# A change to a kernel

A Trainium2 kernel in raw Bass. Each change is traced through the code before it is run; then its result is given, and at the end why.

## The inputs

From the reference program:

~~~python
D_MODEL = 1024
BATCH = 1
SEQ = 2048
DEPTH = 1
HEAD_DIM = 64
N_HEADS_A = 8
N_KV_A = 2
N_HEADS_B = 8
D_A = N_HEADS_A * HEAD_DIM
D_KV_A = N_KV_A * HEAD_DIM
D_B = N_HEADS_B * HEAD_DIM
D_MIX = D_A + D_B
D_IN = D_A + 2 * D_KV_A + 3 * D_B
D_FF = 4 * D_MODEL
D_PLE = 256
GRID_W = 64
ROPE_THETA = 10000.0
ROPE_HALF = HEAD_DIM // 2
Q_BLOCK = 128
DILATED_PATTERNS = ((128, 1), (512, 4), (2048, 16))
N_BUCKETS = 32
MAX_DISTANCE = 1024
EPS = 1e-6
NEG_BIG = -1e30
kernel_name = "hymba_axial_gqa_dilated_swa_encoder_layer"
_drawn_inputs = setup_inputs
def setup_inputs(seed: int = 0) -> dict:
    key = jax.random.key(seed)
    ks = jax.random.split(key, 20)
    nrm = lambda k, shape, scale: jax.random.normal(k, shape, jnp.float32) * scale
    gain = lambda k, shape: 1.0 + 0.05 * jax.random.normal(k, shape, jnp.float32)
    return {
        "x": nrm(ks[0], (BATCH, SEQ, D_MODEL), 1.0),
        "p": nrm(ks[1], (DEPTH, BATCH, SEQ, D_PLE), 1.0),
        "w_in": nrm(ks[2], (DEPTH, D_MODEL, D_IN), D_MODEL ** -0.5),
        "g_attn_pre": gain(ks[3], (DEPTH, D_MODEL)),
        "g_q": gain(ks[4], (DEPTH, HEAD_DIM)),
        "g_k": gain(ks[5], (DEPTH, HEAD_DIM)),
        "g_out_a": gain(ks[6], (DEPTH, D_A)),
        "g_out_b": gain(ks[7], (DEPTH, D_B)),
        "w_out": nrm(ks[8], (DEPTH, D_MIX, D_MODEL), D_MIX ** -0.5),
        "g_attn_post": gain(ks[9], (DEPTH, D_MODEL)),
        "rel_bias": nrm(ks[10], (N_BUCKETS, N_HEADS_B), 0.5),
        "g_mlp_pre": gain(ks[11], (DEPTH, D_MODEL)),
        "w_ff1": nrm(ks[12], (DEPTH, D_MODEL, D_FF), D_MODEL ** -0.5),
        "w_ff2": nrm(ks[13], (DEPTH, D_FF, D_MODEL), D_FF ** -0.5),
        "g_mlp_post": gain(ks[14], (DEPTH, D_MODEL)),
        "g_ple": gain(ks[15], (DEPTH, D_MODEL)),
        "w_ple_gate": nrm(ks[16], (DEPTH, D_MODEL, D_MODEL), D_MODEL ** -0.5),
        "w_ple_proj": nrm(ks[17], (DEPTH, D_PLE, D_MODEL), D_PLE ** -0.5),
    }
def setup_inputs(seed=0):
    import zlib
    import numpy as np
    out = dict(_drawn_inputs(seed))
    spreads = {}
    factors = {'g_ple': 23.875}
    for name, (base, spread) in spreads.items():
        noise = np.random.default_rng([zlib.crc32(name.encode()), seed]).standard_normal(out[name].shape)
        drawn = base * np.exp(spread * noise) if base else spread * noise
        out[name] = __import__('jax').numpy.asarray(drawn.astype(out[name].dtype))
    for name, factor in factors.items():
        out[name] = (out[name] * factor).astype(out[name].dtype)
    return out
~~~

## The kernel

This version passes the check below. Parts that the changes do not touch are left out, as marked.

~~~python
import math
from contextlib import ExitStack
import numpy as np
import concourse.bass as bass
from concourse import mybir
from concourse.alu_op_type import AluOpType as ALU
F32 = mybir.dt.float32
F32R = mybir.dt.float32r
ACT = mybir.ActivationFunctionType
AXX = mybir.AxisListType.X
P = 128
D = 1024
S = 2048
HD = 64
NHA, NKV, NHB = 8, 2, 8
D_AB = 512
D_FF = 4096
KD = D // P
# ... lines 19 to 21 left out
RES = 4
SUB = S // RES
PAD = 16
EPS = 1e-6
NEG = -1e30
BANK = 512
# ... lines 28 to 37 left out
class Kit:
    def __init__(self, nc, ctx, phase):
        self.nc, self.ctx, self.phase = nc, ctx, phase
    def sb(self, name, shape, dt=F32, side=None):
        return self.ctx.enter_context(self.nc.sbuf_tensor(f"{self.phase}_{name}", shape, dt, side=side))
    def banks(self, n=8):
        return [self.ctx.enter_context(self.nc.psum_tensor(f"{self.phase}_bank{i}", [P, BANK], F32)) for i in range(n)]
    def sem(self, name):
        return self.ctx.enter_context(self.nc.semaphore(f"{self.phase}_{name}"))
    def sems(self, name, n):
        return [self.sem(f"{name}{i}") for i in range(n)]
class HeadInputs:
    NU = S // P
    VT = NU + RES * RES
    QK_DMAS, V_DMAS = 4, 1 + 2 * RES * (RES - 1)
# ... lines 53 to 55 left out
        self.q_in = k.sb("q_in", [P, self.NU, 2 * HD])
        self.k_in = k.sb("k_in", [P, self.NU, 2 * HD])
        self.v_in = k.sb("v_in", [P, self.VT, HD])
        self.t_near = k.sb("t_near", [P, TABLE_W - OWN_W])
        self.t_own = [k.sb(f"t_own{u}", [P, 7 * P]) for u in range(2)]
        self.qk_dma, self.v_dma, self.t_dma = k.sem("qk_dma"), k.sem("v_dma"), k.sem("t_dma")
    def load_qk(self, sp, h):
        for to, name in ((self.q_in, "qB"), (self.k_in, "kB")):
# ... lines 64 to 68 left out
    def load_v(self, sp, h):
        v_in, vB = self.v_in, self.scr["vB"]
# ... lines 71 to 81 left out
    def load_near(self, sp, h):
        a = self.scr["table"][bass.ds(h, 1), :, :]
        sp.dma_start(self.t_near[:].rearrange("p (v n) -> p v n", v=7),
                     bass.AP(a.tensor, a.offset + OWN_W + 2 * P - 1,
                             [[ROWS_W - 1, P], [P + 2 * PAD + P, 7], [1, P + 2 * PAD]])).then_inc(self.t_dma, 16)
# ... lines 87 to 112 left out
def project_phase(nc, x, w_in, g_pre, g_q, g_k, rope, ident_d, rel_bias, onehot, scr, step, ident):
# ... lines 114 to 125 left out
    with ExitStack() as ctx:
# ... lines 127 to 176 left out
        def _(sp):
# ... lines 178 to 180 left out
            sp.dma_start(ident[:], ident_d).then_inc(first_in, 16)
# ... lines 182 to 191 left out
            for row in (0, PAD + S):
                sp.dma_start(scr["vB"][row:row + PAD, :], zrow[:]).then_inc(pad_out, 16)
# ... lines 194 to 234 left out
        def _(pool):
# ... lines 236 to 247 left out
            with pool.Fori(0, NBLK // 2) as it:
                for c in range(2 * NCH):
# ... lines 250 to 260 left out
                    pool.tensor_tensor(w_sp[1][:, half, :], w_raw[:, slot, :], w_sp[0][:, half, :].bitcast(F32),
                                       ALU.subtract).then_inc(w_lo, 1)
        @block.tensor
        def _(pe):
            def turn(nb, t):
                pe.wait_ge(xn_done, nb * TT + t + 1)
                for half in range(2):
                    if not (isinstance(nb, int) and t == 0):
                        pe.wait_ge(lo_done, (nb * TT + t) * 2 + half - 1)
                    for j in range(4):
                        kk = 4 * half + j
                        mm = pe.transpose(tp[half][:, j * P:(j + 1) * P], xn[:, t % 2, kk * P:(kk + 1) * P], ident[:])
                    mm.then_inc(tp_done, 1)
# ... lines 274 to 277 left out
            with pe.Fori(0, NBLK // 2) as it:
                for u in range(2):
                    b = it * 2 + u
                    for i in range(NCH):
# ... lines 282 to 286 left out
                        first, last = k0 == 0, k0 + n_k == KD
# ... lines 288 to 313 left out
        def _(act):
# ... lines 315 to 319 left out
            def hi_part(nb, t, par):
                for half in range(2):
                    act.wait_ge(tp_done, (nb * TT + t) * 2 + half + 1)
                    act.activation(xT[par][0][:, 4 * half:4 * half + 4, t * P:(t + 1) * P],
                                   tp[half][:].rearrange("p (k n) -> p k n", k=4), ACT.Copy).then_inc(hi_done, 1)
# ... lines 325 to 329 left out
            with act.Fori(0, NBLK // 2) as it:
                for u in range(2):
                    b = it * 2 + u
                    for i in range(NCH):
# ... lines 334 to 369 left out
                        if i in BIAS_AT:
# ... lines 371 to 373 left out
                            act.activation(vec[:, j, :], bias_bank[j][0:NHB, 0:BIAS_W], ACT.Copy).then_inc(vec_done, 1)
# ... lines 375 to 379 left out
        def _(ve):
# ... lines 381 to 391 left out
            def lo_part(nb, t, par):
                for half in range(2):
                    at = (slice(None), slice(4 * half, 4 * half + 4), slice(t * P, (t + 1) * P))
                    ve.wait_ge(hi_done, (nb * TT + t) * 2 + half + 1)
                    ve.tensor_tensor(xT[par][1][at], tp[half][:].rearrange("p (k n) -> p k n", k=4),
                                     xT[par][0][at].bitcast(F32), ALU.subtract).then_inc(lo_done, 1)
# ... lines 398 to 420 left out
            def rotated(b, which, t):
                n, src, dst = ((NHA, qs, qo), (NKV, ks, ko))[which]
# ... lines 423 to 476 left out
def mixer_a_phase(nc, scr, step, ident, heads, w_ff2, w_late):
    NT = S // P
    G = NHA // NKV
    NC = 2 * G
    NR = 4
    with ExitStack() as ctx:
# ... lines 483 to 485 left out
        kT = [[k.sb(f"kT{g}{h}", [P, S], F32R) for h in range(2)] for g in range(NKV)]
        v_hl = k.sb("v_hl", [P, NT, NKV, 2 * HD], F32R)
        q_in = k.sb("q_in", [P, NHA * 2 * HD])
        qT = [k.sb(f"qT{g}", [P, G, P], F32R) for g in range(NKV)]
        prob = [k.sb(f"prob{u}", [P, G, S]) for u in range(2)]
        pT = [k.sb(f"pT{h}", [P, NR, BANK], F32R) for h in range(2)]
        oT = k.sb("oT", [P, 2, BANK])
# ... lines 493 to 502 left out
        rden = k.sb("rden", [P, G])
        factor = k.sb("factor", [P, 2, 2, G])
        score = ctx.enter_context(nc.psum_tensor("mixa_score", [P, 4 * BANK], F32))
        turned = [ctx.enter_context(nc.psum_tensor(f"mixa_turned{i}", [P, BANK], F32)) for i in range(2)]
        out_acc = [ctx.enter_context(nc.psum_tensor(f"mixa_out_acc{i}", [P, BANK], F32)) for i in range(2)]
        turn_banks = [turned[0][:], turned[1][:]] + [score[:, i * BANK:(i + 1) * BANK] for i in range(4)]
        k_in, v_dma, q_dma = k.sems("k_in", NT // 8), k.sem("v_dma"), k.sem("q_dma")
        wt_in, wt_done, wt_out = k.sem("wt_in"), k.sem("wt_done"), k.sem("wt_out")
        kt_done, kt_hi, kt_lo = k.sem("kt_done"), k.sem("kt_hi"), k.sem("kt_lo")
        v_hi, v_lo = k.sem("v_hi"), k.sem("v_lo")
# ... lines 513 to 516 left out
        o_done, fold_done, half_done, y_done = (k.sem(n) for n in ("o_done", "fold_done", "half_done", "y_done"))
        y_out = k.sems("y_out", 2)
        rows_out = k.sem("rows_out")
        set_done = k.sem("set_done")
# ... lines 521 to 532 left out
        def _(sp):
# ... lines 534 to 538 left out
            for j in range(NT // 4):
                sp.dma_start(k_raw[:, 4 * j:4 * j + 4, :], scr["kA"][j * BT:(j + 1) * BT, :].rearrange(
                    "(j p) c -> p j c", p=P)).then_inc(k_in[j // 2], 16)
            sp.dma_start(v_raw[:], scr["vA"].rearrange("(j p) c -> p j c", p=P)).then_inc(v_dma, 16)
            sp.wait_ge(qt_done, 2)
            load_q(slice(P, 2 * P))
            def store(g, row, count):
                sp.wait_ge(y_done, count)
                sp.dma_start(scr["yA"][row, g * G * HD:(g + 1) * G * HD], y_st[:, g, :]).then_inc(y_out[g], 16)
# ... lines 548 to 607 left out
            sp.wait_ge(y_out[0], 16 * (NT + 1))
            sp.wait_ge(y_out[1], 16 * (NT + 2))
            sp.wait_ge(q_dma, 32 * (NT + 2))
        @block.gpsimd
        def _(pool):
            pool.memset(pT[0][:, 2:4, :].bitcast(F32), 0.0).then_inc(set_done, 1)
            pool.memset(pT[1][:, 2:4, :].bitcast(F32), 0.0).then_inc(set_done, 1)
            pool.memset(heads.v_in[:, heads.NU:, :], 0.0)
            pool.memset(factor[:], 0.0).then_inc(set_done, 1)
            pool.memset(y_half[:], 0.0).then_inc(set_done, 1)
# ... lines 618 to 623 left out
            def merged(U, w):
                pool.wait_ge(exp_done, U * NC + NC)
                pool.wait_ge(row_done, U * 2 + 1)
                pool.tensor_tensor(below[:], nrow[:].unsqueeze(1).broadcast_to([P, 2, G]), nmax[:, w, :, :],
                                   ALU.subtract).then_inc(merge, 1)
# ... lines 629 to 635 left out
            def summed(count, slot, stored, step_at):
# ... lines 637 to 640 left out
                pool.wait_ge(y_out[slot], stored)
                pool.tensor_tensor(y_st[:, slot, :].rearrange("p (h d) -> p h d", h=G), parts[:, :, 0, :],
                                   parts[:, :, 1, :], ALU.add).then_inc(y_done, 1)
            def query_split(V, g):
# ... lines 645 to 650 left out
                pool.tensor_tensor(lower, q_raw[HD:P, :], lower.bitcast(F32), ALU.subtract).then_inc(qt_lo, 1)
                pool.wait_ge(qt_lo, V * 2)
            def block_sums(n, w):
                b11, b12, b21, b22, both, other = block_of
                if w == 0:
                    pool.wait_ge(wt_in, n * 64 + 64)
                    pool.tensor_tensor(both, b11, b22, ALU.add).then_inc(wt_done, 1)
                    pool.tensor_tensor(other, b12, b22, ALU.subtract).then_inc(wt_done, 1)
                else:
# ... lines 660 to 662 left out
                    pool.tensor_tensor(b11, b21, b11, ALU.subtract).then_inc(wt_done, 1)
# ... lines 664 to 697 left out
        def _(pe):
# ... lines 699 to 705 left out
            def scores(V, g, c):
                half, h = c // G, c % G
                if c == 0:
                    pe.wait_ge(qt_lo, 1 if isinstance(V, int) else V * 2)
# ... lines 710 to 730 left out
            def fold_out(count, half):
                pe.wait_ge(o_done, count)
# ... lines 733 to 738 left out
            for n in range(2 * NT // 4):
                g, j0 = n % 2, 4 * (n // 2)
                if n % 4 == 0:
                    pe.wait_ge(k_in[n // 4], 32)
# ... lines 743 to 752 left out
            pe.wait_ge(v_lo, 1)
            pe.wait_ge(set_done, 4)
# ... lines 755 to 783 left out
        def _(act):
            def query_hi(V, g, bank):
                act.wait_ge(qt_done, V + 1)
                act.activation(qT[g][:].rearrange("p h n -> p (h n)"), bank[:], ACT.Copy).then_inc(qt_raw, 1)
            def query_out(V, bank):
                act.wait_ge(qt_done, V + 1)
                act.wait_ge(qt_lo, V * 2 - 2)
                act.activation(q_raw, bank[:], ACT.Copy).then_inc(qt_raw, 1)
# ... lines 792 to 798 left out
            def sums_out(U, half):
                act.wait_ge(pv_done, U * NT + (half + 1) * NT // 2 + 4)
                act.activation(oT[:, half, :], out_acc[half][:], ACT.Copy).then_inc(o_done, 1)
            query_hi(0, 0, out_acc[0])
            query_hi(1, 1, out_acc[1])
            for n in range(2 * NT // 4):
                act.wait_ge(kt_done, n + 1)
                act.activation(kT[n % 2][0][:, (n // 2) * BANK:(n // 2 + 1) * BANK], turn_banks[n % 6], ACT.Copy
                               ).then_inc(kt_hi, 1)
            for c in range(NC - 1):
                exponential(0, 0, c)
                if c == G:
                    act.wait_ge(v_dma, 16)
                    act.activation(v_hl[:, :, :, 0:HD], v_raw[:].rearrange("p j (g d) -> p j g d", g=NKV), ACT.Copy
                                   ).then_inc(v_hi, 1)
            with act.Fori(0, NT) as it:
                for w in range(2):
                    U = it * 2 + w
                    for s in range(NT):
                        act.wait_ge(t_done, U * NT + s + 1)
                        act.wait_ge(pv_done, U * NT + s + 1)
                        act.activation(pT[0][:, s % NR, :], turned[s % 2][:], ACT.Copy).then_inc(hi_done, 1)
# ... lines 821 to 828 left out
                        if s == 7:
                            query_out(U + 2, out_acc[1])
# ... lines 831 to 834 left out
        def _(ve):
            def query_lo(V, g, bank):
                ve.wait_ge(qt_raw, V + 1)
                lower = qT[g][HD:P, :, :].rearrange("p h n -> p (h n)")
                ve.tensor_tensor(lower, bank[HD:P, :], lower.bitcast(F32), ALU.subtract).then_inc(qt_lo, 1)
            def maximum(V, par, c):
                ve.wait_ge(sc_done, V * NC + c + 1)
                ve.tensor_reduce(nmax[:, par, c // G, c % G:c % G + 1], score[:, 2 * (c % 2) * BANK:
                                                                             2 * (c % 2 + 1) * BANK],
                                 AXX, ALU.max, negate=True).then_inc(nm_done, 1)
            def output(count, slot, half):
                ve.wait_ge(fold_done, count)
                ve.tensor_tensor(y_half[:, half, :].rearrange("p (h d) -> p h d", h=G),
                                 out_acc[half][:].rearrange("p (h d) -> p h d", h=G),
                                 factor[:, slot, half, :].unsqueeze(2).broadcast_to([P, G, 2 * HD]), ALU.mult
                                 ).then_inc(half_done, 1)
            query_lo(0, 0, out_acc[0])
            query_lo(1, 1, out_acc[1])
            for n in range(2 * NT // 4):
                at = slice((n // 2) * BANK, (n // 2 + 1) * BANK)
                ve.wait_ge(kt_hi, n + 1)
                ve.tensor_tensor(kT[n % 2][1][:, at], turn_banks[n % 6], kT[n % 2][0][:, at].bitcast(F32),
                                 ALU.subtract).then_inc(kt_lo, 1)
            for c in range(NC):
                maximum(0, 0, c)
            ve.wait_ge(v_hi, 1)
            ve.tensor_tensor(v_hl[:, :, :, HD:2 * HD], v_raw[:].rearrange("p j (g d) -> p j g d", g=NKV),
                             v_hl[:, :, :, 0:HD].bitcast(F32), ALU.subtract).then_inc(v_lo, 1)
            with ve.Fori(0, NT) as it:
                for w in range(2):
                    U = it * 2 + w
                    for s in range(NT):
                        ve.wait_ge(hi_done, U * NT + s + 1)
                        ve.tensor_tensor(pT[1][:, s % NR, :], turned[s % 2][:], pT[0][:, s % NR, :].bitcast(F32),
                                         ALU.subtract).then_inc(lo_done, 1)
# ... lines 870 to 874 left out
                        if s == 5:
                            output(U * 2 + 1, 1 - w, 1)
                            ve.wait_ge(merge, U * MERGE + 3)
                            ve.reciprocal(rden[:], dsum[:]).then_inc(row_done, 1)
                        if s == 13:
                            ve.wait_ge(merge, U * MERGE + 4)
                            ve.wait_ge(y_done, U + 1)
                            output(U * 2 + 2, w, 0)
            output(4 * NT + 1, 1, 1)
def mixer_b_phase(nc, scr, step, ident, heads, feed, consts):
    NU = 16
    NK = 8
    VT = heads.VT
    WIDE = P + 2 * PAD
    SW = S + 2 * PAD
    SLOTS = 4
    with ExitStack() as ctx:
        k = Kit(nc, ctx, "mixb")
        q_in, k_in, v_in, t_near, t_own = heads.q_in, heads.k_in, heads.v_in, heads.t_near, heads.t_own
        kT = [[k.sb(f"kT{u}{h}", [P, SW], F32R) for h in range(2)] for u in range(2)]
        qT = [k.sb(f"qT{u}", [P, S], F32R) for u in range(2)]
        v_hl = [k.sb(f"v_hl{u}", [P, VT, 2 * HD], F32R) for u in range(2)]
        t_oth = [k.sb(f"t_oth{u}", [P, 6, P]) for u in range(2)]
        t_end = [k.sb(f"t_end{u}", [P, 3, RES, P]) for u in range(2)]
        prob = k.sb("prob", [P, SLOTS, 2 * BANK])
        pT = k.sb("pT", [P, 2, NK, 2, P], F32R)
        pre = k.sb("pre", [P, 2, BANK])
        pmax = k.sb("pmax", [P, SLOTS, 3])
        nmax = k.sb("nmax", [P, SLOTS])
        den = k.sb("den", [P, SLOTS])
        rden = k.sb("rden", [P, SLOTS])
        oT = k.sb("oT", [P, 2, 2 * P])
        y_part = k.sb("y_part", [P, 2, 2, 2 * P])
        y_st = k.sb("y_st", [P, 2, 4, HD])
# ... lines 909 to 915 stand in the diff
        pre_done, pre_raw, pre_hi, pre_lo, v_hi, v_lo = (k.sem(n) for n in ("pre_done", "pre_raw", "pre_hi", "pre_lo",
                                                                            "v_hi", "v_lo"))
        sc_done, add_done, nm_done, exp_done = (k.sem(n) for n in ("sc_done", "add_done", "nm_done", "exp_done"))
        t_done, hi_done, lo_done, pv_done = (k.sem(n) for n in ("t_done", "hi_done", "lo_done", "pv_done"))
        o_done, fold_done, y_done = (k.sem(n) for n in ("o_done", "fold_done", "y_done"))
        y_ready = k.sem("y_ready")
        y_out = k.sems("y_out", 2)
# ... lines 923 to 928 stand in the diff
        @block.sync
        def _(sp):
            def load_next(h, nxt):
                sp.wait_ge(pre_done, h * PRE + PRE)
                heads.load_qk(sp, nxt)
                sp.wait_ge(v_lo, h + 1)
                heads.load_v(sp, nxt)
# ... lines 936 to 940 left out
            def store(h, c):
                sp.wait_ge(y_ready, h * 16 + (4 * c + 7))
                a = scr["yB"][4 * c * P:4 * (c + 1) * P, bass.ds(h * HD, HD)]
                sp.dma_start(bass.AP(a.tensor, a.offset, [[D_AB, P], [P * D_AB, 4], [1, HD]]),
                             y_st[:, c % 2, :, :]).then_inc(y_out[c % 2], 16)
# ... lines 946 to 960 left out
            sp.wait_ge(y_out[0], 32 * NHB)
            sp.wait_ge(y_out[1], 32 * NHB - 16)
# ... lines 963 to 966 left out
            for s in y_out:
                sp.wait_ge(s, 32 * NHB + 16)
            sp.wait_ge(feed.const_in, feed.CONSTS)
            for s in feed.out_dma:
                sp.wait_ge(s, 32)
            sp.wait_ge(t_dma, 32 * (NHB + 1))
            sp.wait_ge(qk_dma, 16 * QK_DMAS * (NHB + 1))
# ... lines 974 to 992 stand in the diff
                    pool.tensor_copy(t_oth[par][:, 3 * i:3 * i + 3, :], near[:, v:v + 3, PAD:PAD + P]
                                     ).then_inc(t_done_pool, 1)
                sided = lambda e, r: t_end[par][:, e, r, PAD:P - PAD].rearrange("p (x s n) -> p x s n", s=2, n=PAD)
                for r in range(RES):
                    for x, z in ((0, r), (r + 1, RES)):
                        if x == z:
                            continue
                        v, to = 3 - r + x, x - (x > r)
                        a = near[:, v:v + z - x, 0:PAD]
                        both = bass.AP(a.tensor, a.offset, [[TABLE_W - OWN_W, P], [WIDE, z - x], [P + PAD, 2], [1, PAD]])
                        pool.tensor_copy(sided(1, r)[:, to:to + z - x, :, :], both).then_inc(t_done_pool, 1)
# ... lines 1004 to 1010 stand in the diff
                raw = pre[:, m % 2, :]
                pool.wait_ge(pre_raw, (h - 1) * PRE + (m + 1))
                pool.sem_inc(step, 1)
                at = slice(PAD * (m >= 4) + m % 4 * BANK, PAD * (m >= 4) + (m % 4 + 1) * BANK)
                hi = (qT[par] if m < 4 else kT[par][0])[:, at]
                pool.tensor_scalar(hi, raw, 1.0, 0.0, ALU.mult, ALU.add).then_inc(pre_hi, 1)
                pool.wait_ge(pre_hi, h * PRE + m + 1)
                if m < 4:
                    low = qT[par][HD:P, at]
                    pool.tensor_tensor(low, raw[HD:P, :], low.bitcast(F32), ALU.subtract).then_inc(pre_lo, 1)
                    pool.wait_ge(pre_lo, h * PRE + m + 1)
                else:
                    pool.tensor_tensor(kT[par][1][:, at], raw, hi.bitcast(F32), ALU.subtract).then_inc(pre_lo, 1)
            def split_values(h, par):
                pool.wait_ge(v_dma, h * (16 * V_DMAS) + 16 * V_DMAS)
                pool.sem_inc(step, 1)
                pool.tensor_scalar(v_hl[par][:, :, 0:HD], v_in[:], 1.0, 0.0, ALU.mult, ALU.add).then_inc(v_hi, 1)
                pool.wait_ge(v_hi, h + 1)
                pool.tensor_tensor(v_hl[par][:, :, HD:2 * HD], v_in[:], v_hl[par][:, :, 0:HD].bitcast(F32), ALU.subtract
                                   ).then_inc(v_lo, 1)
            def summed(h, e):
                pool.wait_ge(y_done, h * NU + (2 * e + 4))
                pool.sem_inc(step, 1)
                both = y_part[:, e % 2, :, :]
                pool.tensor_tensor(both[:, :, 0:P], both[:, :, 0:P], both[:, :, P:2 * P], ALU.add).then_inc(y_ready, 1)
                pool.wait_ge(y_ready, h * 16 + (2 * e + 4))
                if e % 2 == 0:
                    pool.wait_ge(y_out[e // 2 % 2], h * 32 + (e // 4 * 16 + 16))
# ... lines 1039 to 1044 stand in the diff
                    summed(h - 1, 7)
                    for m in range(PRE):
                        split_pre(h + 1, 1 - par, m)
                        if m % 2 == 1:
                            summed(h, m // 2)
                    split_values(h + 1, 1 - par)
                    summed(h, 4)
                    pool.wait_ge(t_dma, h * 32 + 64)
# ... lines 1053 to 1055 left out
                    summed(h, 5)
                    summed(h, 6)
            summed(NHB - 1, 7)
        def others(r):
            return [x for x in range(RES) if x != r]
        @block.tensor
        def _(pe):
# ... lines 1063 to 1075 stand in the diff
                if not (isinstance(N, int) and N < 2):
                    pe.wait_ge(add_done, N * 3 - 3)
                sc = score[n % 2]
                q = qT[par][:, n * P:(n + 1) * P]
                for part in range(2):
                    kt = kT[par][part]
                    main = kt[:, PAD:PAD + S].rearrange("p (r m) -> p r m", r=RES)
# ... lines 1083 to 1085 left out
                at = BANK + PAD
                runs = [x for x in ((0, r), (r + 1, RES)) if x[1] > x[0]]
                for a, z in runs:
                    for part in range(2):
                        t = kT[par][part][:, a * SUB + b * P:a * SUB + b * P + WIDE]
# ... lines 1091 to 1094 left out
            def turn(N, n):
                pe.wait_ge(exp_done, N + 1)
                for half in range(2):
                    if not (isinstance(N, int) and N == 0):
                        pe.wait_ge(lo_done, N * 2 + half - 1)
                    for j in range(0 if half else first_tile(n), 4):
                        c = 4 * half + j
                        mm = pe.transpose(turned[half][:, j * P:(j + 1) * P], prob[:, n % SLOTS, c * P:(c + 1) * P],
                                          ident[:])
                    mm.then_inc(t_done, 1)
            def values(N, h, par, n):
# ... lines 1106 to 1110 left out
                pe.wait_ge(y_done, N + 1)
                if 2 <= n < 2 + PRE:
                    pe.wait_ge(pre_raw, h * PRE + (n - 1))
                for c, vt in enumerate(tiles, c0):
                    mm = pe.matmul(out_acc[n % 2][:, 0:2 * P], v_hl[par][:, vt, :],
                                   pT[:, n % 2, c, :, :].rearrange("p h n -> p (h n)"), start=c == c0, stop=c == NK - 1)
                mm.then_inc(pv_done, 1)
            def fold_out(count, n):
                pe.wait_ge(o_done, count)
                for part in range(2):
# ... lines 1121 to 1134 stand in the diff
                    for n in range(NU):
                        N = h * NU + n
                        if n < NU - 2:
                            scores(N + 2, par, n + 2)
                        else:
                            if n == NU - 2:
                                pe.wait_ge(pre_lo, h * PRE + 2 * PRE)
                                pe.wait_ge(v_lo, h + 2)
                            scores(N + 2, 1 - par, n + 2 - NU)
                        if 2 <= n < 2 + PRE:
                            pe.wait_ge(y_done, N + 1)
                            prepare(h + 1, n - 2)
                        turn(N + 1, (n + 1) % NU)
                        fold_out(N + 1, n - 1)
                        values(N, h, par, n)
# ... lines 1150 to 1167 stand in the diff
                act.activation(p, p, ACT.Exp, bias=nmax[:, n % SLOTS:n % SLOTS + 1],
                               accum_out=den[:, n % SLOTS:n % SLOTS + 1]).then_inc(exp_done, 1)
            def turned_hi(N, n):
                for half in range(2):
                    act.wait_ge(t_done, N * 2 + half + 1)
                    j = 0 if half else first_tile(n)
                    act.activation(pT[:, n % 2, 4 * half + j:4 * half + 4, 0, :],
                                   turned[half][:, j * P:].rearrange("p (c n) -> p c n", n=P), ACT.Copy
                                   ).then_inc(hi_done, 1)
# ... lines 1177 to 1186 stand in the diff
                for par in range(2):
                    h = it * 2 + par
                    for n in range(NU):
                        N = h * NU + n
                        if 2 <= n < 2 + PRE:
                            pre_out(h + 1, n - 2)
                        turned_hi(N + 1, n + 1)
                        exponential(N + 2, n + 2)
# ... lines 1195 to 1214 stand in the diff
                sc, slot = score[n % 2], n % SLOTS
                c0, own = first_tile(n), first_own(n)
                wide = sc[:, BANK + PAD:2 * BANK - PAD].rearrange("p (x n) -> p x n", n=WIDE)
                e = sc[:, BANK:BANK + PAD]
                ends = bass.AP(e.tensor, e.offset, [[2 * BANK, P], [WIDE, RES], [1, 2 * PAD]])
                at_oth, at_end = BANK, BANK + 3 * P
                parts = ((prob[:, slot, c0 * P:BANK], sc[:, c0 * P:BANK],
                          t_own[par][:, (3 - b + own) * P:(7 - b + own - c0) * P]),
                         (prob[:, slot, at_oth:at_end].rearrange("p (x n) -> p x n", n=P), wide[:, :, PAD:PAD + P],
                          t_oth[par][:, 3 - r:6 - r, :]),
                         (prob[:, slot, at_end:].rearrange("p (x n) -> p x n", n=2 * PAD), ends,
                          t_end[par][:, edge, r, :].rearrange("p (x n) -> p x n", n=2 * PAD)))
# ... lines 1227 to 1233 left out
            def turned_lo(N, n):
                for half in range(2):
# ... lines 1236 to 1238 left out
                    ve.tensor_tensor(at[:, :, 1, :], turned[half][:, j * P:].rearrange("p (c n) -> p c n", n=P),
                                     at[:, :, 0, :].bitcast(F32), ALU.subtract).then_inc(lo_done, 1)
            def sums_of_two(N, n):
                at = slice(n % SLOTS - 1, n % SLOTS + 1)
                ve.wait_ge(exp_done, N + 1)
                ve.reciprocal(rden[:, at], den[:, at])
            def output(count, n):
# ... lines 1246 to 1259 stand in the diff
                    for n in range(NU):
                        N = h * NU + n
                        if n < NU - 2:
                            add_bias(N + 2, par, n + 2)
                        else:
                            if n == NU - 2:
                                ve.wait_ge(t_done_pool, h * T_COPIES + 2 * T_COPIES)
                            add_bias(N + 2, 1 - par, n + 2 - NU)
                        if n % 2 == 1:
                            ve.wait_ge(y_ready, h * 16 + (n // 2 * 2 + 1))
# ... lines 1270 to 1274 left out
def feed_phase(nc, x, w_ff2, w_tail, pT_d, scr, out, step, ident, feed):
# ... lines 1276 to 1290 left out
    before = lambda i: max([k for k in same(i) if k < i], default=max(same(i)) - NA)
# ... lines 1292 to 1310 left out
    with ExitStack() as ctx:
# ... lines 1312 to 1340 left out
        ple_done, ple_kept, prod_done, o_done = (k.sem(n) for n in ("ple_done", "ple_kept", "prod_done", "o_done"))
# ... lines 1342 to 1371 left out
        def _(sp):
# ... lines 1373 to 1401 left out
            def store_out(b, t):
                sp.wait_ge(o_done, b * 8 + (4 + t) + 3)
# ... lines 1404 to 1456 left out
        def _(pool):
            pool.sem_inc(c_lo, NCOMB)
            pool.sem_inc(o_done, 2)
# ... lines 1460 to 1466 left out
            def low(slot):
                pool.tensor_tensor(w_sp[slot][:, 1, :], w_raw[:, slot, :], w_sp[slot][:, 0, :].bitcast(F32),
                                   ALU.subtract).then_inc(w_lo, 1)
# ... lines 1470 to 1489 left out
        def _(pe):
            def turn(i, t):
                pe.wait_ge(xn_done, i + 1)
                for half in range(2):
                    if not (isinstance(i, int) and i == 0):
                        pe.wait_ge(lo_done, i * 2 + half - 1)
                    for j in range(4):
                        kk = 4 * half + j
                        mm = pe.transpose(tp[half][:, j * P:(j + 1) * P], xn[:, t % 2, kk * P:(kk + 1) * P], ident[:])
                    mm.then_inc(tp_done, 1)
            def chunk(C, slot, ready, kind, b, what, xs, end=False):
# ... lines 1501 to 1541 left out
                src = {"ple": pT}.get(kind, xs)
                freed = lambda t: dve_at(b) + (NA * (GROUPS - 1) + read_by(NP - 1 - t // 2, t % 2))
                first, last = pair == 0, pair == 3 or kind == "ple"
                for t in range(TT):
                    dst = fb[t % 2][:] if kind == "ple" else acc[t][:]
# ... lines 1547 to 1570 left out
            def first_out(t, n):
                dst = acc[2 * (t % 2) + n][:]
# ... lines 1573 to 1649 left out
        def _(act):
# ... lines 1651 to 1653 left out
            def kept(q):
                act.wait_ge(ple_done, (NBLK - 1) * 8 + q + 1)
                act.activation(kept_at(q), fb[q % 2][:], ACT.Copy).then_inc(ple_kept, 1)
# ... lines 1657 to 1690 left out
            def to_total(count, n, t, bank):
                act.wait_ge(acc_done, count)
                act.activation(total[:, t, n * BANK:(n + 1) * BANK], acc[bank][:], ACT.Copy).then_inc(ev_act, 1)
# ... lines 1694 to 1727 left out
            def body(b, u, end=False):
                def weight_hi(i):
# ... lines 1730 to 1732 left out
                    act.activation(w_sp[slot][:, 0, :], w_raw[:, slot, :], ACT.Copy).then_inc(w_hi_ff, 1)
                def mixed_hi(g, m):
                    act.wait_ge(s_step, step_at(b, g, m))
                    act.activation(mixed(0, m), sums[:], ACT.Copy).then_inc(c_hi, 1)
                def hidden_hi(g, j):
# ... lines 1738 to 1740 left out
                    if g == 0 and m < 2:
                        act.wait_ge(o_done, b * 8 + 2)
# ... lines 1743 to 1747 left out
                    act.activation(plain(0, half, m), part(m, half, half), ACT.Copy).then_inc(c_hi, 1)
                for i, c in enumerate(FF):
# ... lines 1750 to 1763 left out
                    if i == P_AT:
                        act.wait_ge(y_dma, b * 144 + (16 if end else 32 * TT + 16))
                        act.wait_ge(acc_done, acc_at(b) + (2 * NP * (GROUPS - 1) + 2))
                        act.activation(flat(0, 0, 1), y_in[:], ACT.Copy).then_inc(p_hi, 1)
# ... lines 1768 to 1801 left out
        def _(ve):
# ... lines 1803 to 1867 left out
            def body(b, u, end=False):
                def plain_lo(g, m, half):
                    ve.wait_ge(c_hi, comb_at(b, g) - NCOMB + ((P_OF if half else A_AT)(m) + 1))
                    ve.tensor_tensor(plain(1, half, m), part(m, half, half), plain(0, half, m).bitcast(F32), ALU.subtract).then_inc(c_lo, 1)
                def mixed_lo(g, m):
                    ve.wait_ge(c_hi, comb_at(b, g) - NCOMB + (S_OF(m) + 1))
                    ve.tensor_tensor(mixed(1, m), sums[:], mixed(0, m).bitcast(F32), ALU.subtract).then_inc(c_lo, 1)
                def mix(g, m):
# ... lines 1876 to 1882 left out
                    ve.tensor_tensor(sums[:, 4, :], a21, a11, ALU.subtract).then_inc(s_step, 1)
# ... lines 1884 to 1929 left out
                def outputs(n):
                    for t in range(TT):
# ... lines 1932 to 1943 left out
                        ve.tensor_tensor(total[at], fs[:, t % 2, :], (res if end else total)[at], ALU.add
                                         ).then_inc(o_done, 1)
# ... lines 1946 to 2016 left out
def layer(nc, rel_bias, onehot, x, w_in, rope, ident_d, w_ff2, w_tail, g_out, g_mlp_pre, g_ple,
# ... lines 2018 to 2021 left out
    scr = {n: nc.dram_tensor(f"scr_{n}", shape, F32, kind="Internal").ap() for n, shape in shapes.items()}
    NF1 = D_FF * D // (P * FeedInputs.CW)
    assert NSPLIT == w_tail.shape[0] - NF1
    with nc.semaphore("step") as step, ExitStack() as ctx:
        whole = Kit(nc, ctx, "layer")
        ident = whole.sb("ident", [P, P])
# ... lines 2028 to 2050 left out
~~~

## The check

Each version is built for the chip and then run in the instruction-level simulator with its race detector on. The run must end, and the outputs must be finite and agree with the reference within bounds. A version can fail by a data race, a semaphore race, a deadlock, NaN or inf, wrong values, a read of memory that it has not written, or a refusal by the build. The simulator fills memory that was never written with NaN and refuses most reads of bytes that still belong to an earlier tile.

## Change 1, to the kernel above

~~~diff
--- before.py
+++ after.py
@@ -909,7 +909,6 @@
         score = [ctx.enter_context(nc.psum_tensor(f"mixb_score{i}", [P, 2 * BANK], F32)) for i in range(2)]
         turned = [ctx.enter_context(nc.psum_tensor(f"mixb_turned{i}", [P, BANK], F32)) for i in range(2)]
         out_acc = [ctx.enter_context(nc.psum_tensor(f"mixb_out_acc{i}", [P, BANK], F32)) for i in range(2)]
-        pre_banks = [out_acc[0][:], out_acc[1][:]] + [score[i // 2][:, i % 2 * BANK:(i % 2 + 1) * BANK] for i in range(4)]
         set_done = k.sem("set_done")
         qk_dma, v_dma, t_dma = heads.qk_dma, heads.v_dma, heads.t_dma
         t_done_pool = k.sem("t_done_pool")
@@ -923,6 +922,8 @@
         QK_DMAS, V_DMAS = heads.QK_DMAS, heads.V_DMAS
         T_COPIES = 2 + 6 * (RES - 1)
         PRE = 8
+        ENTRY = (0, 4, 5, 6, 7, 1, 2, 3)
+        entry_bank = [score[i % 2][:, BANK:] if i in (2, 3) else out_acc[i % 2][:] for i in range(PRE)]
         block = ctx.enter_context(nc.Block())
         first_tile = lambda n: int(n % RES in (0, RES - 1))
         first_own = lambda n: int(n % RES == RES - 1)
@@ -974,19 +975,11 @@
             sp.wait_ge(v_dma, 16 * V_DMAS * (NHB + 1))
         @block.gpsimd
         def _(pool):
-            for u in range(2):
+            def padding(u):
                 for h in range(2):
                     pool.memset(kT[u][h][:, 0:PAD].bitcast(F32), 0.0)
                     pool.memset(kT[u][h][:, PAD + S:SW].bitcast(F32), 0.0).then_inc(set_done, 1)
                 pool.memset(t_end[u][:], NEG).then_inc(set_done, 1)
-            for s in y_out:
-                pool.sem_inc(s, 16)
-            pool.memset(oT[:, 1, :], 0.0).then_inc(set_done, 1)
-            pool.memset(rden[:, SLOTS - 1:SLOTS], 0.0).then_inc(set_done, 1)
-            pool.memset(y_part[:, 1, :, :], 0.0).then_inc(set_done, 1)
-            pool.sem_inc(o_done, 1)
-            pool.sem_inc(y_done, 1)
-            pool.sem_inc(y_ready, 1)
             def tables(par):
                 near = t_near[:].rearrange("p (v n) -> p v n", v=7)
                 for i, v in enumerate((0, 4)):
@@ -1004,7 +997,8 @@
                         pool.tensor_copy(sided(0, r)[:, to:to + z - x, 1, :], near[:, v:v + z - x, PAD + P:WIDE]
                                          ).then_inc(t_done_pool, 1)
                         pool.tensor_copy(sided(2, r)[:, to:to + z - x, 0, :], a).then_inc(t_done_pool, 1)
-            pool.wait_ge(set_done, 9)
+            padding(0)
+            pool.wait_ge(set_done, 3)
             pool.wait_ge(t_dma, 32)
             tables(0)
             def split_pre(h, par, m):
@@ -1039,6 +1033,17 @@
                 pool.sem_inc(step, 1)
                 pool.tensor_tensor(y_st[:, e // 2 % 2, e % 2 * 2:e % 2 * 2 + 2, :], both[:, :, 0:HD], both[:, :, HD:P],
                                    ALU.add).then_inc(y_ready, 1)
+            split_values(0, 0)
+            padding(1)
+            for s in y_out:
+                pool.sem_inc(s, 16)
+            pool.memset(oT[:, 1, :], 0.0).then_inc(set_done, 1)
+            pool.memset(rden[:, SLOTS - 1:SLOTS], 0.0).then_inc(set_done, 1)
+            pool.memset(y_part[:, 1, :, :], 0.0).then_inc(set_done, 1)
+            pool.wait_ge(set_done, 9)
+            pool.sem_inc(o_done, 1)
+            pool.sem_inc(y_done, 1)
+            pool.sem_inc(y_ready, 1)
             with pool.Fori(0, NHB // 2) as it:
                 for par in range(2):
                     h = it * 2 + par
@@ -1063,13 +1068,17 @@
             def prepare(h, m):
                 if m == 0:
                     pe.wait_ge(qk_dma, h * (16 * QK_DMAS) + 16 * QK_DMAS)
-                first = isinstance(h, int)
-                if first and m >= 6:
-                    pe.wait_ge(pre_lo, m - 5)
                 src = q_in if m < 4 else k_in
                 for j in range(4):
-                    mm = pe.transpose(pre_banks[m % (6 if first else 2)][:, j * P:(j + 1) * P],
-                                      src[:, 4 * (m % 4) + j, :], ident[:])
+                    mm = pe.transpose(out_acc[m % 2][:, j * P:(j + 1) * P], src[:, 4 * (m % 4) + j, :], ident[:])
+                mm.then_inc(pre_done, 1)
+            def enter(i):
+                m = ENTRY[i]
+                if i >= 4:
+                    pe.wait_ge(pre_lo, (1, 2, 5, 6)[i - 4])
+                src = q_in if m < 4 else k_in
+                for j in range(4):
+                    mm = pe.transpose(entry_bank[i][:, j * P:(j + 1) * P], src[:, 4 * (m % 4) + j, :], ident[:])
                 mm.then_inc(pre_done, 1)
             def scores(N, par, n):
                 r, b = n // RES, n % RES
@@ -1121,14 +1130,19 @@
                     mm = pe.transpose(out_acc[n % 2][:, part * P:(part + 1) * P], oT[:, n % 2, part * P:(part + 1) * P],
                                       ident[:])
                 mm.then_inc(fold_done, 1)
-            for m in range(PRE):
-                prepare(0, m)
-            pe.wait_ge(set_done, 9)
-            pe.wait_ge(pre_lo, PRE)
+            pe.wait_ge(qk_dma, 16 * QK_DMAS)
+            for i in range(5):
+                enter(i)
+            pe.wait_ge(set_done, 3)
+            pe.wait_ge(pre_lo, 5)
             scores(0, 0, 0)
             scores(1, 0, 1)
+            for i in range(5, PRE):
+                enter(i)
+            turn(0, 0)
+            pe.wait_ge(pre_lo, PRE)
             pe.wait_ge(v_lo, 1)
-            turn(0, 0)
+            pe.wait_ge(set_done, 9)
             with pe.Fori(0, NHB // 2) as it:
                 for par in range(2):
                     h = it * 2 + par
@@ -1150,18 +1164,16 @@
             fold_out(NHB * NU + 1, NU - 1)
         @block.scalar
         def _(act):
-            def pre_hi_part(h, par, m):
-                act.wait_ge(pre_done, h * PRE + m + 1)
-                dst = qT[par][:, m * BANK:(m + 1) * BANK] if m < 4 else kT[par][0][:, PAD + (m - 4) * BANK:
-                                                                               PAD + (m - 3) * BANK]
-                act.activation(dst, pre_banks[m % 6], ACT.Copy).then_inc(pre_hi, 1)
+            def entry_hi(i):
+                m = ENTRY[i]
+                act.wait_ge(pre_done, i + 1)
+                dst = qT[0][:, m * BANK:(m + 1) * BANK] if m < 4 else kT[0][0][:, PAD + (m - 4) * BANK:
+                                                                           PAD + (m - 3) * BANK]
+                act.activation(dst, entry_bank[i], ACT.Copy).then_inc(pre_hi, 1)
             def pre_out(h, m):
                 act.wait_ge(pre_done, h * PRE + m + 1)
                 act.wait_ge(pre_lo, h * PRE + m - 1)
                 act.activation(pre[:, m % 2, :], out_acc[m % 2][:], ACT.Copy).then_inc(pre_raw, 1)
-            def value_hi(h, par):
-                act.wait_ge(v_dma, h * (16 * V_DMAS) + 16 * V_DMAS)
-                act.activation(v_hl[par][:, :, 0:HD], v_in[:], ACT.Copy).then_inc(v_hi, 1)
             def exponential(N, n):
                 act.wait_ge(nm_done, N + 1)
                 p = prob[:, n % SLOTS, first_tile(n) * P:]
@@ -1177,10 +1189,11 @@
             def sums_out(N, n):
                 act.wait_ge(pv_done, N + 1)
                 act.activation(oT[:, n % 2, :], out_acc[n % 2][:, 0:2 * P], ACT.Copy).then_inc(o_done, 1)
-            for m in range(PRE):
-                pre_hi_part(0, 0, m)
+            for i in range(6):
+                entry_hi(i)
             exponential(0, 0)
-            value_hi(0, 0)
+            entry_hi(6)
+            entry_hi(7)
             exponential(1, 1)
             turned_hi(0, 0)
             with act.Fori(0, NHB // 2) as it:
@@ -1195,20 +1208,17 @@
                         sums_out(N, n)
         @block.vector
         def _(ve):
-            def pre_lo_part(h, par, m):
-                ve.wait_ge(pre_hi, h * PRE + m + 1)
+            def entry_lo(i):
+                m = ENTRY[i]
+                ve.wait_ge(pre_hi, i + 1)
                 if m < 4:
                     at = slice(m * BANK, (m + 1) * BANK)
-                    low = qT[par][HD:P, at]
-                    ve.tensor_tensor(low, pre_banks[m % 6][HD:P, :], low.bitcast(F32), ALU.subtract).then_inc(pre_lo, 1)
+                    low = qT[0][HD:P, at]
+                    ve.tensor_tensor(low, entry_bank[i][HD:P, :], low.bitcast(F32), ALU.subtract).then_inc(pre_lo, 1)
                 else:
                     at = slice(PAD + (m - 4) * BANK, PAD + (m - 3) * BANK)
-                    ve.tensor_tensor(kT[par][1][:, at], pre_banks[m % 6], kT[par][0][:, at].bitcast(F32), ALU.subtract
+                    ve.tensor_tensor(kT[0][1][:, at], entry_bank[i], kT[0][0][:, at].bitcast(F32), ALU.subtract
                                      ).then_inc(pre_lo, 1)
-            def value_lo(h, par):
-                ve.wait_ge(v_hi, h + 1)
-                ve.tensor_tensor(v_hl[par][:, :, HD:2 * HD], v_in[:], v_hl[par][:, :, 0:HD].bitcast(F32), ALU.subtract
-                                 ).then_inc(v_lo, 1)
             def add_bias(N, par, n):
                 r, b = n // RES, n % RES
                 edge = 0 if b == 0 else 2 if b == RES - 1 else 1
@@ -1246,14 +1256,17 @@
                 ve.wait_ge(fold_done, count)
                 ve.tensor_scalar(y_part[:, n // 2 % 2, n % 2, :], out_acc[n % 2][:, 0:2 * P],
                                  rden[:, n % SLOTS:n % SLOTS + 1], None, ALU.mult).then_inc(y_done, 1)
-            for m in range(PRE):
-                pre_lo_part(0, 0, m)
+            for i in range(5):
+                entry_lo(i)
             ve.wait_ge(t_dma, 32)
             ve.wait_ge(t_done_pool, T_COPIES)
             add_bias(0, 0, 0)
+            entry_lo(5)
             add_bias(1, 0, 1)
-            value_lo(0, 0)
+            entry_lo(6)
+            entry_lo(7)
             turned_lo(0, 0)
+            ve.wait_ge(set_done, 9)
             with ve.Fori(0, NHB // 2) as it:
                 for par in range(2):
                     h = it * 2 + par
~~~

### Trace

1. Hunks in order.
 - `pre_banks` is removed.
 - `ENTRY` and `entry_bank` are added. Entries 0, 4 and 6 use out_acc[0]; entries 1, 5 and 7 use out_acc[1]; entries 2 and 3 use the second bank of score[0] and score[1].
 - Pool setup: `padding(u)` covers the kT pads and t_end. `padding(0)` precedes a wait of `set_done` 3 and `tables(0)`. Then come `split_values(0, 0)`, `padding(1)`, the y_out credits, three memsets, a wait of 9, and the credits to o_done, y_done and y_ready.
 - TensorE: `prepare` uses out_acc only; `enter` is new; the first scores follow five entries; `turn(0, 0)` moves ahead of the v_lo wait.
 - ScalarE: `entry_hi` replaces `pre_hi_part`; `value_hi` goes.
 - VectorE: `entry_lo` replaces `pre_lo_part`; `value_lo` goes; a `set_done` 9 wait is added before the loop.

2. Does every reuse of an entry bank wait for its readers? `pe.wait_ge(pre_lo, (1, 2, 5, 6)[i - 4])` gives these cases:
 - Entry 4 reuses out_acc[0] after pre_lo 1, which is entry 0.
 - Entry 5 reuses out_acc[1] after 2, which is entry 1.
 - Entry 6 reuses out_acc[0] after 5, which is entry 4.
 - Entry 7 reuses out_acc[1] after 6, which is entry 5.

 Each `entry_lo(i)` first waits `pre_hi` i+1, so the ScalarE read is over too. VectorE alone increments pre_lo here, because `split_pre` follows a `pre_raw` from the loop. No threshold is one short.

3. The borrowed score banks. `scores(0, 0, 0)` writes both banks of score[0], whose second bank held entry 2; score[1] held entry 3. `pe.wait_ge(pre_lo, 5)` covers entries 0 to 4. The Trainium skill's PSUM page makes two engines in one bank and quadrant an error. Entries 5 to 7 touch out_acc while VectorE reads score, which are different banks.

4. Are the operands of the first scores ready? The first five of ENTRY are 0, 4, 5, 6, 7: qT columns 0 to 511 and all four key blocks. Scores 0 and 1 read qT columns 0 to 255. The kT[0] pads come from `padding(0)`, with three increments (two kT, one t_end), hence `set_done` 3. Pool issues no further increment until it has passed its own wait for 3, so PE's 3 cannot be met by others. Entries 5 to 7 later write qT columns 512 to 2047, disjoint from those reads. Score 4 is the first to need column 512; it lies in the loop, behind `pe.wait_ge(pre_lo, PRE)`.

5. Circular wait at entry? By hand:
 - PE does entries 0 to 4; entry 4 needs only entry 0's hi and lo. ScalarE does hi 0 to 4, VectorE lo 0 to 4, and PE reaches pre_lo 5.
 - PE issues scores 0 and 1 without `add_done`, since N < 2, then entry 5. ScalarE does hi 5 and stops in `exponential(0, 0)` for nm_done 1.
 - VectorE, after t_dma 32 and t_done_pool 20, does `add_bias(0, 0, 0)`, then lo 5, making pre_lo 6.
 - PE has done entry 6 at pre_lo 5 and now does entry 7. ScalarE does exp 0, hi 6, hi 7, then waits for nm_done 2.
 - VectorE's `add_bias(1, 0, 1)` follows scores 1, already issued; then lo 6 and 7.
 - PE's `turn(0, 0)` needs exp_done 1 only. ScalarE runs exp 1 and `turned_hi`, VectorE `turned_lo`.

 No queue waits on something behind itself.

6. Table count: two t_oth copies, then runs per r of 1, 2, 2, 1, six in all, three copies each: 2 + 18 = 20 = T_COPIES. `tables(0)` writes t_end[0] after the set_done 3 wait, so the NEG fill has landed. `tables` for par 1 is in the loop, after the set_done 9 wait, which covers t_end[1].

7. Values. `split_values(0, 0)` waits v_dma 16·V_DMAS, increments v_hi to 1, waits for it, and increments v_lo to 1. The loop's `split_values(h + 1, ...)` expects v_hi h+2, so the counts continue. The load's `sp.wait_ge(v_lo, h + 1)` frees v_in only after both Pool reads. The operands are SBUF only, legal on GpSimd; the wait between the two answers the GPSIMD page's warning about consecutive Pool instructions. The issue of the first v loads is left out; the removed `value_hi` waited on the same count.

8. Moved memsets and credits. set_done totals 3 + 3 + 3 = 9. Who reads these bytes early?
 - PE's `fold_out(1, -1)` reads oT[:, 1, :]; PE waits set_done 9 before the loop.
 - VectorE's first output reads rden column 3 and writes y_part[:, 1, 1, :]; the new `ve.wait_ge(set_done, 9)` covers both.
 - kT[1] pads are first read by scores with par 1, in PE's loop after 9.
 - ScalarE's oT writes follow pv_done, hence that PE wait.

9. Could another increment meet the credited thresholds? `fold_out(1, -1)` waits o_done 1. ScalarE's first o_done follows pv_done from `values(0, ...)`, issued behind that fold, so only Pool's credit serves. VectorE's first y_done follows fold_done, so it comes after that credit was seen; y_done and o_done credits may land apart, but `values` asks y_done 1. Can that 1 be VectorE's while Pool's is still missing? Pool issues o_done first and y_done directly after. Either way `values(0)` writes out_acc[0], whose last user, entry 6, is covered by pre_lo 8, and the arrangement of the pair and its consumers is kept from before. y_ready is incremented by Pool alone; a y_out store follows y_ready, hence the 16s.

10. Counters entering the loop: pre_done, pre_hi and pre_lo are each 8, as `pre_out` (pre_done 9, pre_lo 7 for m = 0) and `split_pre` (pre_hi 9) expect. `load_next` for h = 0 waits pre_done 8; the TensorE page says matmuls finish in program order, so all q_in and k_in reads are over. The loop's `prepare(h + 1, n - 2)` waits for the new qk_dma.

11. Turned banks: `turn(0, 0)` is their first use here, and turn 1 waits lo_done. Moving it ahead of v_lo exposes nothing.

12. Names: `entry_bank` uses PRE, defined just above it; no printed use of `pre_banks`, `value_hi` or `value_lo` remains. Each new slice is one 512-column bank.

13. The riskiest access is the first score write over entries held in score[0] and score[1]; `pe.wait_ge(pre_lo, 5)` closes it. Next is the late rden memset, closed by VectorE's wait for 9. No printed line leads to a failure, so a pass is the forecast; residual doubt lies with the unseen SP lines and the credit pair of step 9.

Verdict before the run: it passes the check (chance of passing: 88 in 100).

### Result

The version failed with a semaphore race.

~~~text
SemaphoreRace: DVE (I-8686) increments semaphore 209:mixb_y_done from 1 to 2 and is not ordered after PE (I-6523)'s wait for it >= 1, which can be met by Pool (I-6020) (incremented it to 1) and also by this update: on hardware the wait may pass after either.
~~~

## Trying a fix

PE's wait is `pe.wait_ge(y_done, N + 1)` in `values` at N = 0. It counts Pool's credit, 0 to 1. DVE's 1 to 2 is the first `output`, after fold_done 1 from the fold PE issues before that wait, so it is not ordered after the wait. It must therefore follow Pool's credit. Before the change the credits preceded `tables(0)`, and VectorE's wait for T_COPIES ordered it after them. The change put them last, with o_done first: PE can fold, and VectorE can increment y_done, before Pool's credit. Step 9 asks this but wrongly calls the arrangement kept. The repair must order y_done's credit before VectorE's increment. Crediting y_done ahead of o_done does so through PE's o_done wait and fold_done, and keeps the late setup.

~~~diff
--- before.py
+++ after.py
@@ -1042,6 +1042,6 @@
             pool.memset(y_part[:, 1, :, :], 0.0).then_inc(set_done, 1)
             pool.wait_ge(set_done, 9)
+            pool.sem_inc(y_done, 1)
             pool.sem_inc(o_done, 1)
-            pool.sem_inc(y_done, 1)
             pool.sem_inc(y_ready, 1)
             with pool.Fori(0, NHB // 2) as it:
~~~

The chain becomes Pool's y_done, Pool's o_done, PE's fold, fold_done, VectorE's y_done, so the uncounted increment follows the counted one. ScalarE's o_done still follows `values`, behind PE's o_done wait. y_ready has one incrementer, and each y_out store follows y_ready. No total changes. What remains is a second fault that the first hid, such as a left-out wait touched by the extra `step` increment in `split_values(0, 0)`; that weighs little. Chance of passing: 90 in 100.

The patched version passed the check.

The run confirms that the swap closes the race and that no other fault shows in this check; the patched version was not run on a chip. The patch cures the fault: the credit is now ordered ahead of VectorE's increment. It adds no wait and gives up no part of the change. The try's "The repair must order y_done's credit before VectorE's increment" is too narrow: ordering that increment after PE's wait would meet the rule as well. The forecast's doubt about `step` rested on left-out lines, and the pass shows no fault there. The printed code shows no other credit to mend.

## Why change 1 failed

The rule: an increment that a wait for at least a count did not count is safe when it is ordered after that wait, or after the increments that the wait counted. The order on VectorE's queue, where the `t_done_pool` wait stands ahead of the loop, gave the second of these in the starting kernel. The `set_done` 9 waits cannot replace it, since the credits come after that count.

On a chip (not run) the code suggests no harm. VectorE's increment meeting the wait means more work done, and `out_acc[0]`, which `values(0)` writes, was freed by `pre_lo` 8.

The trace in hindsight. Step 9 went wrong. It asked the right question, "Can that 1 be VectorE's while Pool's is still missing?", then closed it on harmlessness: "Either way `values(0)` writes out_acc[0]". The check rejects an ambiguous wait whatever bytes it guards.

The sentence "VectorE's first y_done follows fold_done, so it comes after that credit was seen" proves order after the `o_done` credit only. "Pool issues o_done first and y_done directly after" shows that the `y_done` credit lay outside that chain. The patched version needs only those two lines exchanged.

"The arrangement of the pair and its consumers is kept from before" is false: the diff moves the credits behind the signals that VectorE waits on. Step 8 is sound for the memsets, but its count does not cover the credits after it. Step 13 ranked the pair as residual doubt, but its "No printed line leads to a failure" is false: the two `sem_inc` lines, the `output` function and the wait in `values` are all printed.

To carry over. When a credit given by `sem_inc` moves past the signal that its consumers wait on, check every other engine's increment of the same semaphore: one that the wait does not count is safe when it is ordered after the credit, or after the wait that the credit meets. An ambiguous wait fails this check even where no data is at risk.
